# A change to a kernel

A Trainium2 kernel in raw Bass. Each change is traced through the code before it is run; then its result is given, and at the end why.

## The inputs

From the reference program:

~~~python
D_MODEL = 1024
BATCH = 1
SEQ = 256
DEPTH = 2
N_EVEN = (DEPTH + 1) // 2
N_ODD = DEPTH // 2
GLA_HEADS = 4
GLA_DK = 64
GLA_DV = 128
GLA_GATE_RANK = 16
GLA_GATE_TAU = 16.0
GLA_CHUNK = 64
DSA_HEADS = 4
DSA_HEAD_DIM = 128
IDX_HEADS = 8
IDX_DIM = 64
DSA_TOPK = 256
POOL_WINDOWS = (2, 4, 8, 16)
POOL_GROUPS = 4
POOL_CH = 128
SB_HEADS = 4
SB_HEAD_DIM = 128
BLOCK_Q = 128
ROPE_THETA = 10000.0
NORM_EPS = 1e-6
D_FF = ((8 * D_MODEL + 3 * 256 - 1) // (3 * 256)) * 256
AB_SPLITS = (GLA_HEADS * GLA_DK, GLA_HEADS * GLA_DK, GLA_HEADS * GLA_DV, GLA_GATE_RANK,
             GLA_HEADS * GLA_DV,
             DSA_HEADS * DSA_HEAD_DIM, DSA_HEADS * DSA_HEAD_DIM, DSA_HEADS * DSA_HEAD_DIM,
             IDX_HEADS * IDX_DIM, IDX_DIM, IDX_HEADS)
AB_IN = sum(AB_SPLITS)
D_MIX_AB = GLA_HEADS * GLA_DV + DSA_HEADS * DSA_HEAD_DIM
CD_SPLITS = (POOL_GROUPS * POOL_CH, SB_HEADS * SB_HEAD_DIM, SB_HEADS * SB_HEAD_DIM,
             SB_HEADS * SB_HEAD_DIM)
def setup_inputs(seed=0):
    out = dict(first_inputs(seed))
    for name, value in second_inputs(seed + 1).items():
        if name != "x":
            out[name + "_2"] = value
    return out
def setup_inputs(seed=0):
    import zlib
    import numpy as np
    out = dict(_drawn_inputs(seed))
    spreads = {}
    factors = {'gla_gate_b': 8.0,
     'dsa_q_norm': 5.413,
     'dsa_k_norm': 6.76,
     'sb_q_norm': 5.036,
     'sb_k_norm': 4.875,
     'lambda_q1_2': 6.035,
     'lambda_k1_2': 5.227,
     'lambda_q2_2': 2.91,
     'attn_subln_g_2': 4.968,
     'ffn_norm_g_2': 4.506,
     'final_norm_g_2': 2.716}
    for name, (base, spread) in spreads.items():
        noise = np.random.default_rng([zlib.crc32(name.encode()), seed]).standard_normal(out[name].shape)
        drawn = base * np.exp(spread * noise) if base else spread * noise
        out[name] = __import__('jax').numpy.asarray(drawn.astype(out[name].dtype))
    for name, factor in factors.items():
        out[name] = (out[name] * factor).astype(out[name].dtype)
    return out
~~~

## The kernel

This version passes the check below. Parts that the changes do not touch are left out, as marked.

~~~python
import math
import concourse.bass as bass
from concourse import mybir
from concourse.alu_op_type import AluOpType as ALU
F32 = mybir.dt.float32
F32R = mybir.dt.float32r
I32 = mybir.dt.int32
ACT = mybir.ActivationFunctionType
AX = mybir.AxisListType.X
T = 256
M = 16
L = T + M
# ... lines 13 to 21 left out
E_N = 16
CAP = 2 * L // E_N
# ... lines 24 to 30 left out
TILES = ((0, 128), (128, 128), (256, 16))
# ... lines 32 to 128 left out
        self.t, self.full, self.n, self.taken, self.before, self.done = t, full, n, taken, before, done
    def v(self, *shape):
        a = self.t[:, 0:math.prod(shape)]
        if len(shape) == 1:
            return a
        if len(shape) == 2:
            return a.rearrange("p (a b) -> p a b", b=shape[1])
        return a.rearrange("p (a b c) -> p a b c", b=shape[1], c=shape[2])
class Banks:
    def __init__(self, nc):
        self.t = [nc.alloc_psum_tensor(f"P{i}", [128, 512], F32) for i in range(NBANK)]
        self.full = [nc.alloc_semaphore(f"full{i}") for i in range(NBANK)]
        self.taken = [nc.alloc_semaphore(f"taken{i}") for i in range(NBANK)]
        self.n_full, self.n_taken = [0] * NBANK, [0] * NBANK
        self.turn, self.held, self.uses = 0, {}, {}
    def take(self, key, takers=1, hold=False):
        while self.turn % NBANK in self.held.values():
            self.turn += 1
        i = self.turn % NBANK
        self.turn += 1
        before = self.n_taken[i]
        self.n_full[i] += 1
        self.n_taken[i] += takers
        if hold:
            self.held[key] = i
        assert key not in self.uses, key
        self.uses[key] = Use(self.t[i], self.full[i], self.n_full[i], self.taken[i], before, self.n_taken[i])
        return self.uses[key]
# ... lines 157 to 163 left out
    def v(self, a, b):
        return self.t[:, 0:a * b].rearrange("p (a b) -> p a b", b=b)
# ... lines 166 to 169 left out
class Ring:
    def __init__(self, nc):
# ... lines 172 to 176 left out
        for j, key in enumerate(LOADS):
# ... lines 178 to 185 left out
    def take(self, *shape, at=None):
        n = math.prod(shape)
        o = self.at if at is None else at
        if at is None:
            self.at += n
        a = self.t[:, o:o + n]
        if len(shape) == 1:
            return a
        names = "abcd"[:len(shape)]
        spec = f"p ({' '.join(names)}) -> p {' '.join(names)}"
        return a.rearrange(spec, **{c: s for c, s in zip(names[1:], shape[1:])})
def flat(a):
    return a.rearrange("p a b -> p (a b)")
def bc(ap, *shape):
    return ap.to_broadcast([128, *shape])
SEMS = [
    "first_used", "vecs", "cols_in", "cond_in", "ones_in", "consts", "x", "pos", "narrow", "small", "gup", "later", "poolw", "ex0", "ex1", "ex2", "ex3", "ex4", "last0", "last1", "last2", "last3", "last4", "last5", "lastu0", "lastu1", "out",
    "czeros", "cols", "cond", "ada", "mod", "xr", "sa", "square", "squares", "ln", "rs", "lnsq", "hs", "hn",
    "swap", "angle", "trig", "g1one", "gate_a", "gate_d", "decay_a", "decay_d", "cosm", "rope", "qeke", "kdqd", "atzero", "score",
    "topk", "state", "nsq", "norm", "logit", "soft", "softmax", "silu_g", "mix",
# ... lines 206 to 212 stand in the diff
        sbt = nc.alloc_sbuf_tensor
        self.A, self.out = A, out
        self.sem = {n: nc.alloc_semaphore(n) for n in SEMS}
        with nc.sbuf_tensor("TAIL", [128, TAIL + SLOT], F32) as t:
            self.TAIL = t[:, TAIL:TAIL + SLOT]
        self.C = sbt("C", [128, CN], F32)
# ... lines 219 to 240 left out
        self.CC = flat(self.ab.OT[:, 2:4, :])
# ... lines 242 to 279 left out
        self.first = {x: Slot(t, self.sem[f"ex{i}"], 16, None) for i, (x, t) in enumerate(zip(keys, places))}
# ... lines 281 to 283 left out
    def cc(self, name, a=0, b=None):
        if name in LOFF:
            o, n = LOFF[name]
            return self.CL[:, o:o + n]
        o, n = COFF[name]
        return self.C[:, o + a:o + (n if b is None else b)]
# ... lines 290 to 335 left out
        self.m8 = [s.take(8), s.take(8)]
# ... lines 337 to 393 left out
class ExpertViews:
    def __init__(self, s):
        self.LG = s.take(L)
        self.AFF, self.MSK, self.SV = s.take(3, 16), s.take(3, 16), s.take(3, 16)
        self.mx, self.sm = s.take(3), s.take(3)
        self.WK = s.take(6 + L)
        self.m8 = s.take(8)
        self.OH = s.take(3, E_N * CAP)
        assert 4 + KC * L <= s.at, s.at
        self.GAIN, self.SEL, self.RQ = s.take(KC), s.take(16), s.take(3, 3)
# ... lines 404 to 407 left out
        self.OG, self.OGT, self.Y = s.take(3, E_N * 64), s.take(8, L), s.take(2, D)
        assert s.at <= o, s.at
        s.at = o
        self.XF = s.take(2, D, at=s.at)
        self.FT = s.take(3, D)
        self.XG = s.take(2, KC, CAP)
        s.at = 14336
# ... lines 415 to 421 stand in the diff
        self.ss, self.fr = s.take(2, 2), s.take(2, 4)
        assert s.at <= 21440, s.at
def pe_bank(nc, k, key, takers=1, hold=False):
    u = k.banks.take(key, takers, hold)
    if u.before:
        nc.tensor.wait_ge(u.taken, u.before)
    return u
def pe_busy(nc, k, u, n, cols=256):
    for _ in range(n):
        nc.tensor.matmul(u.t[:, 0:cols], k.cc("ones"), k.C[:, 0:cols], start=True, stop=True)
def pe_chunk(nc, k, key, wap, j, h, n, hn=None, busy=0):
    u = pe_bank(nc, k, key)
    pe_busy(nc, k, u, busy)
# ... lines 435 to 437 left out
        ins = nc.tensor.matmul(u.t[:, 0:n], wap[:, c, j * 128:(j + 1) * 128], h[:, c, :], start=c == 0, stop=c == KC - 1)
# ... lines 439 to 443 left out
        ins = nc.tensor.matmul(u.t[0:m, :], h[:, c, r:r + m], wap[:, c, :], start=c == 0, stop=c == KC - 1)
    ins.then_inc(u.full, 1)
    return u
class PeStat:
    def __init__(self, nc, k, name, c0):
        self.nc, self.k, self.name, self.c0, self.n, self.u = nc, k, name, c0, 0, None
    def upto(self, n):
# ... lines 451 to 453 left out
        while self.n < n:
            c = self.n
            nc.tensor.wait_ge(k.sem["square"], SQ[self.name] + c + 1)
            ins = nc.tensor.matmul(self.u.t[:, 0:L - c0], k.cc("ones"), k.H[:, c, c0:L], start=c == 0, stop=c == KC - 1)
# ... lines 458 to 461 left out
def pe_norm(nc, k, name, squares, sem, n):
# ... lines 463 to 465 left out
    nc.tensor.matmul(u.t[:, 0:m], k.cc("ones"), squares, start=True, stop=True).then_inc(u.full, 1)
def pe_out_stat(nc, k, name, c0):
    u = pe_bank(nc, k, ("rms", name))
    nc.tensor.wait_ge(k.sem["squares"], 6 * OUT_STATS.index(name) + 6)
    nc.tensor.matmul(u.t[:, 0:L - c0], k.cc("ones"), k.H[:, 0, c0:L], start=True, stop=False)
    nc.tensor.wait_ge(k.sem["square"], SQ[name] + KC)
    nc.tensor.matmul(u.t[:, 0:L - c0], k.cc("ones"), k.H[:, KC - 1, c0:L], start=False, stop=True).then_inc(u.full, 1)
# ... lines 473 to 482 left out
        ins = pe.matmul(u.t[:, 0:n], wl[:, m, :], mh[:, m, :], start=False, stop=m == KC - 1)
# ... lines 484 to 502 left out
def pe_ab(nc, k):
    pe, s, v, P, ring = nc.tensor, k.sem, k.ab, k.banks, k.ring
    ones = k.cc("ones")
# ... lines 506 to 559 left out
        ins = pe.matmul(u.t[:, 256 * i:256 * i + 256], v.G1[0:17, i * 128:(i + 1) * 128], k.GUP[0:17, :], start=True, stop=True)
# ... lines 561 to 573 left out
        ins = pe.transpose(u.v(2, 8)[:, i, :], v.IWR[0:8, i * 128:(i + 1) * 128], k.cc("ident")[0:8, 0:8])
# ... lines 575 to 689 left out
    def turned(i):
        LG = v.LG1 if i else v.LG0
# ... lines 692 to 743 left out
def pe_ffn(nc, k, layer):
    pe, s, v, P = nc.tensor, k.sem, k.ffn[layer], k.banks
# ... lines 746 to 759 left out
    def gate_up_first():
        uses = [pe_bank(nc, k, ("raw", layer, n), takers=2) for n in range(4)]
# ... lines 762 to 817 left out
def pe_cd(nc, k):
    pe, s, v, P, ring = nc.tensor, k.sem, k.cd, k.banks, k.ring
# ... lines 820 to 826 left out
    def first():
        uses = [pe_bank(nc, k, ("sq", j), takers=2) for j in range(4)]
        P.turn = P.held["ffn", 0, 0]
# ... lines 830 to 885 left out
    after = k.cc("after")
# ... lines 887 to 908 left out
def pe_diff(nc, k):
    pe, s, v, P, ring = nc.tensor, k.sem, k.diff, k.banks, k.ring
    def lam():
        u = pe_bank(nc, k, "lam")
        pe.wait_ge(s["lam_d"], 2)
        pe.matmul(u.t[:, 0:2], k.cc("ones"), v.LM[:, 0:2], start=True, stop=True).then_inc(u.full, 1)
# ... lines 915 to 924 left out
    def first():
        uses = [pe_bank(nc, k, ("q2", j)) for j in range(4)]
        P.turn = P.held["ffn", 1, 0]
# ... lines 928 to 985 left out
        for j, (kr, km) in enumerate(TILES):
# ... lines 987 to 1001 left out
        for j, (kr, km) in enumerate(TILES):
# ... lines 1003 to 1042 left out
def pe_experts(nc, k):
    pe, s, v, P, ring = nc.tensor, k.sem, k.ex, k.banks, k.ring
    ident, ones = k.cc("ident"), k.cc("ones")
    u = pe_bank(nc, k, "router")
    pe.wait_ge(s["routed"], 1)
    for c in range(KC):
        t, o = P["diff", "out", c], 32 * (c % 4)
        pe.wait_ge(t.taken, t.done)
# ... lines 1051 to 1056 stand in the diff
        pe.matmul(u.t[:, i:i + 1], k.HWC[:, r:r + 128], ones[:, 0:1], start=i == 0, stop=False, skip_group_check=True)
    pe.wait_ge(s["square"], SQ["ffn2"] + KC)
    for i, (r, m) in enumerate(TILES):
        ins = pe.matmul(u.t[0:m, i:i + 1], k.H[:, KC - 1, r:r + m], ones[:, 0:1], start=False, stop=True, skip_group_check=True)
    ins.then_inc(u.full, 1)
    u = pe_bank(nc, k, "route")
    t = P["router"]
    pe.wait_ge(t.taken, t.done)
    pe.wait_ge(s["sel"], 1)
    for i, (r, m) in enumerate(TILES):
        ins = pe.matmul(u.v(3, 16)[0:m, i, :], v.LG[:, r:r + m], v.SEL, start=True, stop=True)
    ins.then_inc(u.full, 1)
    def turn_tokens(i):
        r, m = TILES[i]
        for half in range(2):
            u = pe_bank(nc, k, ("tokens", i, half))
            for c in range(4):
                ins = pe.transpose(u.t[0:m, c * 128:(c + 1) * 128], k.X[:, half * 4 + c, r:r + m], ident)
# ... lines 1075 to 1112 stand in the diff
                                v.FT[0:m, i, o:o + 256], start=i == 0, stop=i == 2)
        ins.then_inc(u.full, 1)
    def turn_picks(e, half):
        t = P["picks", e, half]
        for q in range(2):
            u, r = pe_bank(nc, k, ("turned", e, 2 * half + q)), 64 * q
            if q == 0:
                pe_busy(nc, k, u, 1 if (e, half) == (0, 0) else 0)
                pe.wait_ge(t.taken, t.done)
            for c in range(2):
                o = 256 * half + 128 * c
                ins = pe.transpose(u.v(2, CAP)[:, c, :], v.XT[r:r + CAP, o:o + 128], ident[r:r + CAP, r:r + CAP])
            ins.then_inc(u.full, 1)
    def back_map(g):
        u = pe_bank(nc, k, ("back", g))
        for i, (r, m) in enumerate(TILES):
            pe.wait_ge(s["og"], i + 1)
            ins = pe.transpose(u.t[0:NP, r:r + m], v.OG[0:m, i, g * 128:g * 128 + NP], ident[0:m, 0:m])
        ins.then_inc(u.full, 1)
    def gate_up(e, i):
# ... lines 1133 to 1135 left out
        pieces = (e, i) == (E_N - 1, 3)
        if not pieces:
            pe.wait_ge(wu.sem, wu.n)
        if (e, i) == (0, 0):
            pe_busy(nc, k, u, 1)
# ... lines 1141 to 1162 left out
    def down(e, i, u):
# ... lines 1164 to 1169 left out
        for c in range(4):
# ... lines 1171 to 1174 left out
            pe.matmul(u.t[0:CAP, :], hs, w.v(4, 1024)[:, c, 0:512], start=first, stop=end)
            ins = pe.matmul(u.t[64:64 + CAP, :], hs, w.v(4, 1024)[:, c, 512:1024], start=first, stop=end)
            if e == 0 and c == 1:
                ins.then_inc(s["first_used"], 1)
        if i < 3:
            ins.then_inc(s["edown"], 1)
            w.left = (s["edown"], 3 * e + i + 1)
# ... lines 1182 to 1190 left out
    def turn_residual(i):
        t = P["comb", 6, KC - 1]
        pe.wait_ge(t.taken, t.done)
        for half in range(2):
            u = pe_bank(nc, k, ("fin", i, half), hold=True)
            for c in range(4):
                pe.matmul(u.t[:, c * 128:(c + 1) * 128], k.X[:, 4 * half + c, M + 128 * i:M + 128 * i + 128], ident,
                          start=c == 0, stop=False, skip_group_check=True)
    def combine_last():
        t = P["eo", E_N - 1]
        pe.wait_ge(t.taken, t.done)
        pe.wait_ge(P["back", 7].taken, P["back", 7].done)
        for i in range(2):
            for half in range(2):
# ... lines 1205 to 1212 stand in the diff
        if 1 <= e <= 8:
            back_map(e - 1)
        if e in COMBINE_AT:
            combine(COMBINE_AT[e])
        for i in range(1, 4):
# ... lines 1218 to 1223 stand in the diff
        turn_hidden(e, 3)
        if e < E_N - 1:
            pick(e + 1, 0)
            pick(e + 1, 1)
        for i in range(1, 4):
            down(e, i, u)
            if i == 2 and e < E_N - 1:
# ... lines 1231 to 1244 left out
def act_out(nc, u, dst, src, f=ACT.Copy, **kw):
    nc.scalar.wait_ge(u.full, u.n)
    nc.scalar.activation(dst, src, f, **kw).then_inc(u.taken, 1)
# ... lines 1248 to 1280 left out
def act_ab(nc, k, high):
    act, s, v, P = nc.scalar, k.sem, k.ab, k.banks
# ... lines 1283 to 1312 left out
    act.activation(flat(v.SIN), v.AN, ACT.Sin).then_inc(s["trig"], 1)
    act.wait_ge(s["angle"], 12)
    act.activation(flat(v.COS), v.AK, ACT.Sin).then_inc(s["trig"], 1)
# ... lines 1316 to 1402 left out
    for n, i in enumerate((1, 0)):
        LG = v.LG1 if i else v.LG0
        act.wait_ge(s["soft"], n + 1)
        for hd in range(4):
            act.activation(LG[:, hd, :], LG[:, hd, :], ACT.Exp, bias=v.mx[i][:, hd:hd + 1],
                           accum_out=v.sm[i][:, hd:hd + 1]).then_inc(s["logit"], 1)
# ... lines 1409 to 1422 left out
    act.activation(flat(v.RL), flat(v.RL), ACT.Silu).then_inc(s["silu_g"], 1)
# ... lines 1424 to 1496 left out
    act, s, v, P = nc.scalar, k.sem, k.ffn[layer], k.banks
# ... lines 1498 to 1543 left out
    act, s, v, P = nc.scalar, k.sem, k.cd, k.banks
# ... lines 1545 to 1552 left out
    act, s, v, P = nc.scalar, k.sem, k.diff, k.banks
# ... lines 1554 to 1563 left out
    act, s, v, P = nc.scalar, k.sem, k.cd, k.banks
# ... lines 1565 to 1648 left out
def act_diff(nc, k, split):
    act, s, v, P = nc.scalar, k.sem, k.diff, k.banks
# ... lines 1651 to 1657 left out
    def attend(hd):
# ... lines 1659 to 1661 left out
        for i, (r, m) in enumerate(TILES):
            act.wait_ge(s["amax"], 9 * hd + 3 * i + 3)
            for z in range(2):
                u = P["qk", hd, i, z]
                act.activation(v.PB[hd % 2][z][0:m, i, :], u.t[0:m, 0:L], ACT.Exp, scale=0.125, bias=v.mx[hd][0:m, i, z:z + 1],
                               accum_out=v.sm[hd][0:m, i, z:z + 1]).then_inc(u.taken, 1)
# ... lines 1668 to 1671 left out
        for j, (kr, km) in enumerate(TILES):
# ... lines 1673 to 1757 left out
def act_experts(nc, k):
    act, s, v, P = nc.scalar, k.sem, k.ex, k.banks
    act_out(nc, P["router"], v.LG, P["router"].t[:, 0:L])
    act_rms(nc, k, "ffn2", P["rms", "ffn2"].t[:, 0:3], D, v.RQ[:, 2, :])
    u, roots = P["route"], v.RQ[:, 0, :]
    act.wait_ge(u.full, u.n)
    act.wait_ge(s["rscaled"], 1)
    for i, (r, m) in enumerate(TILES):
        act.activation(v.AFF[0:m, i, :], u.v(3, 16)[0:m, i, :], ACT.Exp, bias=v.mx[0:m, i:i + 1], scale=roots[0:m, i:i + 1],
                       accum_out=v.sm[0:m, i:i + 1]).then_inc(s["rexp"] if i < 2 else u.taken, 1)
    def turn_tokens(i):
        m = TILES[i][1]
        for half in range(2):
            act_out(nc, P["tokens", i, half], v.FT[0:m, i, half * 512:half * 512 + 512], P["tokens", i, half].t[0:m, :],
# ... lines 1772 to 1777 stand in the diff
            act_out(nc, u, v.XT[0:CAP, 256 * half:256 * half + 256], u.t[0:CAP, 0:256])
    def gate(e, i):
        u = P["egu", e, i]
        act.wait_ge(u.full, u.n)
        if 4 * e + i >= 2:
            t = P["egu", e, i - 2] if i >= 2 else P["egu", e - 1, i + 2]
            act.wait_ge(t.taken, t.done)
        act.activation(v.SG[:, i % 2, :], u.t[0:CAP, :], ACT.Silu).then_inc(s["esilu"], 1)
    act_table(nc, SET_SILU)
    pick(0)
    for e in range(E_N):
        gate(e, 0)
        if 1 <= e <= 8:
            act_out(nc, P["back", e - 1], v.OGT[0:NP, e - 1, :], P["back", e - 1].t[0:NP, 0:L])
        for i in range(1, 4):
            gate(e, i)
        if e < E_N - 1:
# ... lines 1795 to 1797 left out
            pick(e + 1)
# ... lines 1799 to 1802 left out
        if e == 0:
            act.wait_ge(s["yzero"], 1)
# ... lines 1805 to 1807 left out
        act.activation(v.Y[r:r + CAP, g % 2, 0:512], u.t[0:CAP, :], ACT.Copy).then_inc(u.taken, 1)
    def squares(i, half):
        u, n = P["fin", i, half], 2 * i + half
        act.wait_ge(u.full, u.n)
        act.activation(k.HWC[:, 512 * n:512 * n + 512], u.t[:, :], ACT.Square, accum_out=v.ss[:, i, half:half + 1]).then_inc(u.taken, 1)
    def root(i):
        a = v.fr[:, i, 1:2]
        act.wait_ge(s["fin_rs"], 5 * i + 1)
        act.activation(a, v.fr[:, i, 0:1], ACT.Ln, bias=k.cc("eps"), scale=1.0 / D).then_inc(s["fin_root"], 1)
        act.wait_ge(s["fin_root"], 2 * i + 1)
        act.activation(a, a, ACT.Exp, scale=-0.5).then_inc(s["fin_root"], 1)
    def final(i):
        x = v.XF[:, i, 512:1024]
        act.wait_ge(s["weighed"], 2 * i + 2)
        act.wait_ge(s["fin_rs"], 5 * i + 5)
        act.activation(x, x, ACT.Identity, scale=v.fr[:, i, 3:4]).then_inc(s["final_a"], 1)
# ... lines 1824 to 1839 left out
def dve_rms_begin(nc, k, name, ps, n, r, v, a):
    i, s, u = RMS_AT[name], k.sem, k.banks["rms", name]
    nc.vector.wait_ge(s["ln"], 2 * i + 1)
    nc.vector.tensor_scalar(v, ps, 1.0 / n, EPS, ALU.mult, ALU.add).then_inc(u.taken, 1)
    nc.vector.wait_ge(s["ln"], 2 * i + 2)
    nc.vector.tensor_tensor(r, a, a, ALU.mult).then_inc(s["rs"], 1)
def dve_rms_end(nc, k, name, r, v, a):
# ... lines 1847 to 1851 left out
    nc.vector.scalar_tensor_tensor(out=r, in0=v, scalar=1.5, in1=a, op0=ALU.add, op1=ALU.mult).then_inc(s["rs"], 1)
# ... lines 1853 to 1874 left out
def dve_heads_refine(nc, k, name, bufs, src, weight, *half):
    s, dve = k.sem, nc.vector
    for z in half:
# ... lines 1878 to 1883 left out
        dve.scalar_tensor_tensor(out=r, in0=v, scalar=1.5, in1=a, op0=ALU.add, op1=ALU.mult).then_inc(s["rs"], 1)
        dve.wait_ge(s["rs"], rms_done(n))
        dve.scalar_tensor_tensor(out=x, in0=x, scalar=weight, in1=r, op0=ALU.mult, op1=ALU.mult).then_inc(s["norm"], 1)
def dve_rope(nc, k, n, dst, sw, tmp, sinv, swaps):
# ... lines 1888 to 1892 left out
    dve.tensor_tensor(dst, sw, tmp, ALU.add).then_inc(s["rope"], 1)
def dve_ada_sums(nc, k, n):
# ... lines 1895 to 1899 left out
    for g in range(4):
        src = w.v(4, D)[:, g, :]
        nc.vector.scalar_tensor_tensor(out=src, in0=src, scalar=1.0, in1=k.CB[:, :], op0=ALU.mult, op1=ALU.mult,
                                       accum_out=k.MOD[:, layer, 4 * i + g:4 * i + g + 1]).then_inc(k.sem["ada"], 1)
def dve_mod(nc, k, n):
# ... lines 1905 to 1907 left out
    nc.vector.tensor_tensor(m, m, k.vv("ada_b", o, o + 4), ALU.add).then_inc(k.sem["mod"], 1)
# ... lines 1909 to 1914 left out
def dve_adjusted(nc, k, layer, part):
    nc.vector.wait_ge(k.sem["mod"], max(ADA_AT[layer, 6 * part + 2], ADA_AT[layer, 6 * part + 3]) + 1)
    w = k.vv("ffn_norm" if part else "mix_norm", layer * 8, layer * 8 + 8)
    nc.vector.scalar_tensor_tensor(out=k.SA[:, 2 * layer + part, :], in0=k.MOD[:, layer, 24 * part + 8:24 * part + 16], scalar=1.0,
                                   in1=w, op0=ALU.add, op1=ALU.mult).then_inc(k.sem["sa"], 1)
# ... lines 1920 to 1930 left out
def dve_residual(nc, k, u, ps, c, c0, gate):
    xs = k.X[:, c, c0:L]
    if gate is None:
        nc.vector.tensor_tensor(xs, ps, xs, ALU.add).then_inc(u.taken, 1)
    else:
        nc.vector.scalar_tensor_tensor(out=xs, in0=ps, scalar=gate[:, c:c + 1], in1=xs, op0=ALU.mult, op1=ALU.add).then_inc(u.taken, 1)
def dve_squares(nc, k, stat, c, c0):
    s, done = k.sem, 6 * OUT_STATS.index(stat)
# ... lines 1939 to 1941 left out
    nc.vector.tensor_tensor(k.H[:, 0, c0:L], k.H[:, 0, c0:L], k.H[:, c - 1, c0:L], ALU.add).then_inc(s["squares"], 1)
def dve_mix_low(nc, k, name, mix, *chunks):
    mh, ml = k.mix_parts(name)
    for n, c in enumerate(chunks):
        nc.vector.wait_ge(k.sem["mixhi"], MIX_AT[name] + n + 1)
        nc.vector.tensor_tensor(ml[:, c, :], mix[:, c, :], mh[:, c, :].bitcast(F32), ALU.subtract).then_inc(k.sem["mixlo"], 1)
def dve_out_low(nc, k, name, i):
# ... lines 1949 to 1951 left out
    nc.vector.tensor_tensor(w.out(w.r, c), w.out(w.t, c), k.out_high(name, i).bitcast(F32), ALU.subtract).then_inc(k.sem["outlo"], 1)
def dve_raw_low(nc, k, layer, c):
    s, v = k.sem, k.ffn[layer]
    nc.vector.wait_ge(s["rawhi"], 9 * layer + c + 2)
    nc.vector.scalar_tensor_tensor(out=v.RAW[:, 1, c, 0:T], in0=k.X[:, c, M:L], scalar=k.SA[:, 2 * layer + 1, c:c + 1],
                                   in1=v.RAW[:, 0, c, 0:T].bitcast(F32), op0=ALU.mult, op1=ALU.subtract).then_inc(s["rawlo"], 1)
def dve_out_proj(nc, k, name, n, c0, gate, stat, low=None):
    layer = {"ab": 0, "cd": 1}.get(name)
    if layer is not None:
# ... lines 1961 to 1963 left out
        nc.vector.tensor_tensor(v.RAW[:, 1, :, T:T + 2], bc(k.shift(layer, 1).rearrange("p (a b) -> p a b", b=1), KC, 2),
                                v.RAW[:, 0, :, T:T + 2].bitcast(F32), ALU.subtract).then_inc(s["rawlo"], 1)
# ... lines 1966 to 1977 left out
def dve_ab(nc, k, low):
    dve, s, v, P = nc.vector, k.sem, k.ab, k.banks
# ... lines 1980 to 1987 left out
    dve.tensor_scalar(kk, an, 1.0 / (2 * math.pi), MAGIC, ALU.mult, ALU.add).then_inc(s["angle"], 1)
    dve.wait_ge(s["angle"], 4)
    dve.tensor_scalar(kk, kk, -MAGIC, None, ALU.add).then_inc(s["angle"], 1)
    rest = 2 * math.pi
    for i in range(4):
# ... lines 1993 to 1996 left out
        dve.scalar_tensor_tensor(out=an, in0=kk, scalar=-part, in1=an, op0=ALU.mult, op1=ALU.add).then_inc(s["angle"], 1)
# ... lines 1998 to 2003 left out
    dve.tensor_scalar(kk, kk, -1.0, math.pi / 2, ALU.mult, ALU.add).then_inc(s["angle"], 1)
# ... lines 2005 to 2009 left out
    def mod(i):
        u = P["ada_t", i]
        dve.wait_ge(u.full, u.n)
        dve.tensor_tensor(k.MOD[:, 0, 4 * i:4 * i + 4], u.t[:, 0:4], k.vv("ada_b", 4 * i, 4 * i + 4), ALU.add).then_inc(u.taken, 1)
    def adjusted(h):
# ... lines 2015 to 2017 left out
        dve.scalar_tensor_tensor(out=k.SA[:, 0, a:b], in0=k.MOD[:, 0, 8 + a:8 + b], scalar=1.0, in1=k.vv("mix_norm", a, b),
                                 op0=ALU.add, op1=ALU.mult).then_inc(s["sa"], 1)
# ... lines 2020 to 2131 left out
    for n, i in enumerate((1, 0)):
        LG, nk = (v.LG1 if i else v.LG0), 128 * (i + 1)
# ... lines 2134 to 2144 left out
    for n, i in enumerate((1, 0)):
        LG = v.LG1 if i else v.LG0
# ... lines 2147 to 2191 left out
def dve_ffn(nc, k, layer, low, split):
    dve, s, v, P = nc.vector, k.sem, k.ffn[layer], k.banks
# ... lines 2194 to 2209 left out
    for i in range(12):
        if i < 11:
            for j in range(2):
# ... lines 2213 to 2217 left out
                if f < 2:
# ... lines 2219 to 2224 left out
                    dve.scalar_tensor_tensor(out=v.HF[:, f, :], in0=v.RG[:, 2 * f + 1, :], scalar=v.RB[:, 2 * f + 1, :],
                                             in1=v.SG[:, f, :], op0=ALU.add, op1=ALU.mult).then_inc(s["rawrow"], 1)
# ... lines 2227 to 2236 left out
                dve.tensor_tensor(v.HR[:, f % NHD, 1, :], v.HF[:, f % 2, :], v.HR[:, f % NHD, 0, :].bitcast(F32),
                                  ALU.subtract).then_inc(s["hid"], 1)
# ... lines 2239 to 2257 left out
def dve_cd(nc, k, low):
    dve, s, v, P = nc.vector, k.sem, k.cd, k.banks
# ... lines 2260 to 2266 left out
    def low_of(name, j):
        w, n = k.ring[name], CD_AT[name, j]
        dve.wait_ge(s["cdhi"], n + 1)
        if name == "sv":
            a, b = 1024 * j, 1024 * j + 1024
            dve.tensor_tensor(w.r[:, a:b], w.t[:, a:b], k.ring["sk"].r[:, a:b].bitcast(F32), ALU.subtract).then_inc(s["cdlo"], 1)
            return
        dve.tensor_tensor(w.out(w.r, j), w.out(w.t, j), v.UH[:, n % CD_PLACES].bitcast(F32), ALU.subtract).then_inc(s["cdlo"], 1)
# ... lines 2275 to 2280 left out
    for c in range(KC):
        dve.wait_ge(s["xhi"], c + 1)
        dve.tensor_tensor(v.XL[:, c, :], k.HX[:, c, :], v.XH[:, c, :].bitcast(F32), ALU.subtract).then_inc(s["xlo"], 1)
# ... lines 2284 to 2299 left out
    for g in range(4):
# ... lines 2301 to 2304 left out
        dve.tensor_tensor(v.W4[g][:, :, M:L], p[:, :, M:L], p[:, :, M - o:L - o], ALU.add).then_inc(s["pool"], 1)
        prev = v.W4[g]
    for hd in range(4):
        dve.wait_ge(s["sabs"], 3 * hd + 3)
        dve.scalar_tensor_tensor(out=v.LB[:, hd, :], in0=v.Z[:, hd, :], scalar=0.0, in1=v.AB[:, hd, :], op0=ALU.min,
                                 op1=ALU.subtract).then_inc(s["lsig"], 1)
        dve.wait_ge(s["lsig"], 4 * hd + 1)
        dve.tensor_tensor(v.Z[:, hd, :], v.LB[:, hd, :], v.Z[:, hd, :], ALU.subtract).then_inc(s["lsig"], 1)
# ... lines 2313 to 2318 left out
    for hd in range(4):
        u = P["stick", hd]
        dve.wait_ge(u.full, u.n)
        dve.tensor_tensor(v.LB[:, hd, :], u.t[:, 0:384], v.LB[:, hd, :], ALU.add).then_inc(u.taken, 1)
# ... lines 2323 to 2325 left out
        dve.tensor_tensor(x, x, v.U[:, hd, M:L], ALU.subtract).then_inc(s["pool"], 1)
# ... lines 2327 to 2335 left out
def dve_diff(nc, k, split):
    dve, s, v, P = nc.vector, k.sem, k.diff, k.banks
    LM = v.LM
    def low(c):
# ... lines 2340 to 2342 left out
        dve.scalar_tensor_tensor(out=v.HL[:, c, :], in0=k.X[:, c, :], scalar=k.vv("mix2", c, c + 1), in1=v.HH[:, c, :].bitcast(F32),
                                 op0=ALU.mult, op1=ALU.subtract).then_inc(s["dhl"], 1)
# ... lines 2345 to 2361 left out
    dve.scalar_tensor_tensor(out=LM[:, 0:1], in0=LM[:, 2:3], scalar=LAM0, in1=LM[:, 3:4], op0=ALU.add, op1=ALU.subtract).then_inc(s["lam_d"], 1)
    def rope(name, src, j, n):
# ... lines 2364 to 2370 left out
        dve.tensor_tensor(src[:, j, :], x, v.bufs[j % 2][:, 0, 0:L], ALU.add).then_inc(s["drope"], 1)
    def attend(hd):
# ... lines 2373 to 2381 left out
        for i, (r, m) in enumerate(TILES):
# ... lines 2383 to 2393 left out
            dve.scalar_tensor_tensor(out=P0[0:m, i, :], in0=P0[0:m, i, :], scalar=sm[0:m, i, 0:1], in1=P1[0:m, i, :],
                                     op0=ALU.mult, op1=ALU.subtract).then_inc(s["asoft"], 1)
# ... lines 2396 to 2415 left out
    def convolve(j):
# ... lines 2417 to 2419 left out
        for t in (1, 2):
            dve.wait_ge(s["conv"], 4 * j + t)
            dve.scalar_tensor_tensor(out=v.CX[:, j, :], in0=v.U[:, j, t:L + t], scalar=cv[:, t, j:j + 1], in1=v.CX[:, j, :],
                                     op0=ALU.mult, op1=ALU.add).then_inc(s["conv"], 1)
# ... lines 2424 to 2469 left out
        convolved(j)
    groups = k.cc("ident").rearrange("p (g e) -> p e g", e=32)[:, 0:16, :]
    dve.tensor_reduce(k.ex.SEL, groups, AX, ALU.add).then_inc(s["sel"], 1)
    dve_mix_low(nc, k, "diff", v.MIX, *range(KC))
    dve_out_low(nc, k, "diff", 0)
# ... lines 2475 to 2480 stand in the diff
    dve.wait_ge(s["wkzero"], 2)
    for a, b, m in ((0, 2, 128), (2, 3, TILES[2][1])):
        dve.tensor_reduce(v.mx[0:m, a:b], u.v(3, 16)[0:m, a:b, :], AX, ALU.max, negate=True).then_inc(s["rmax"], 1)
    dve_rms_end(nc, k, "ffn2", roots, v.RQ[:, 1, :], v.RQ[:, 2, :])
    dve.wait_ge(s["rs"], rms_done("ffn2"))
    dve.wait_ge(s["rmax"], 2)
    dve.tensor_tensor(v.mx, v.mx, roots, ALU.mult).then_inc(s["rscaled"], 1)
    for i, (r, m) in enumerate(TILES):
        if i < 2:
            dve.wait_ge(s["rexp"], i + 1)
        else:
            dve.wait_ge(u.taken, u.done)
# ... lines 2493 to 2515 stand in the diff
        for half in range(2):
            take_pick(e, half)
    def take_pick(e, half):
        u = P["picks", e, half]
        dve.wait_ge(u.full, u.n)
        dve.tensor_copy(v.XT[64:64 + CAP, 256 * half:256 * half + 256], u.t[64:64 + CAP, 0:256]).then_inc(u.taken, 1)
    def gather_picks(e):
        for q in range(4):
            u = P["turned", e, q]
            dve.wait_ge(u.full, u.n)
# ... lines 2526 to 2548 stand in the diff
        if n >= 2:
            t = P["eturn", e, i - 2] if i >= 2 else P["eturn", e - 1, i + 2]
            dve.wait_ge(t.full, t.n)
        dve.tensor_tensor(v.HT[:, i % 2, :], u.t[64:64 + CAP, :], v.SG[:, i % 2, :], ALU.mult).then_inc(u.taken, 1)
    def turned(e, i):
# ... lines 2554 to 2558 left out
        dve.tensor_copy(v.HD[e % 2][:, 4 * i:4 * i + 4, :], u.v(4, CAP)).then_inc(u.taken, 1)
    def combine(g):
        for c in range(KC):
            u = P["comb", g, c]
            dve.wait_ge(u.full, u.n)
            if c == 0:
                t = P["diff", "out", KC - 1] if g == 0 else P["comb", g - 1, KC - 1]
                dve.wait_ge(t.taken, t.done)
# ... lines 2567 to 2576 stand in the diff
            pick(e + 1)
            gather_picks(e + 1)
        u, g, r = P["eo", e], e // 2, 64 * (e % 2)
        dve.wait_ge(u.full, u.n)
        if e == 0:
            dve.wait_ge(s["yzero"], 1)
# ... lines 2583 to 2585 left out
        dve.tensor_copy(v.Y[r:r + CAP, g % 2, 512:1024], u.t[64:64 + CAP, :]).then_inc(u.taken, 1)
    def weighed(i, half):
        u = P["fin", i, half]
        dve.wait_ge(u.taken, u.done)
        dve.tensor_tensor(v.XF[:, i, half * 512:half * 512 + 512], u.t[:, :], k.CB[:, half * 512:half * 512 + 512], ALU.mult).then_inc(s["weighed"], 1)
    def sums(i):
        f, n = v.fr[:, i, :], 5 * i
        for half in range(2):
            u = P["fin", i, half]
            dve.wait_ge(u.taken, u.done)
        dve.tensor_tensor(f[:, 0:1], v.ss[:, i, 0:1], v.ss[:, i, 1:2], ALU.add).then_inc(s["fin_rs"], 1)
        dve.wait_ge(s["fin_rs"], n + 1)
        dve.tensor_scalar(f[:, 2:3], f[:, 0:1], 1.0 / D, EPS, ALU.mult, ALU.add).then_inc(s["fin_rs"], 1)
    def root(i):
        f, n = v.fr[:, i, :], 5 * i
        dve.wait_ge(s["fin_root"], 2 * i + 2)
        dve.tensor_tensor(f[:, 3:4], f[:, 1:2], f[:, 1:2], ALU.mult).then_inc(s["fin_rs"], 1)
        dve.wait_ge(s["fin_rs"], n + 3)
        dve.scalar_tensor_tensor(out=f[:, 2:3], in0=f[:, 2:3], scalar=-0.5, in1=f[:, 3:4], op0=ALU.mult, op1=ALU.mult).then_inc(s["fin_rs"], 1)
        dve.wait_ge(s["fin_rs"], n + 4)
        dve.scalar_tensor_tensor(out=f[:, 3:4], in0=f[:, 2:3], scalar=1.5, in1=f[:, 1:2], op0=ALU.add, op1=ALU.mult).then_inc(s["fin_rs"], 1)
    def final(i):
        x = v.XF[:, i, 0:512]
        dve.wait_ge(s["weighed"], 2 * i + 1)
        dve.wait_ge(s["fin_rs"], 5 * i + 5)
        dve.tensor_scalar(x, x, v.fr[:, i, 3:4], None, ALU.mult).then_inc(s["final_d"], 1)
    dve.wait_ge(s["fin_in"], 16)
# ... lines 2613 to 2633 left out
    pool, s, v, P = nc.gpsimd, k.sem, k.ab, k.banks
# ... lines 2635 to 2663 left out
    pool, s, v, P = nc.gpsimd, k.sem, k.cd, k.banks
# ... lines 2665 to 2668 left out
def pool_diff(nc, k):
    pool, s, v, P = nc.gpsimd, k.sem, k.diff, k.banks
# ... lines 2671 to 2681 left out
    pool.tensor_tensor(k.WS, k.WS, gain.rearrange("p (c a) -> p c a", a=1).to_broadcast([128, KC, SMALL]), ALU.mult).then_inc(s["routed"], 1)
    pool.tensor_copy(k.ex.GAIN, gain).then_inc(s["routed"], 1)
def pool_experts(nc, k):
    pool, s, v, P = nc.gpsimd, k.sem, k.ex, k.banks
    pool.wait_ge(P["rms", "ffn2"].full, P["rms", "ffn2"].n)
    pool.memset(v.WK[0:16, 0:6], 2.0).then_inc(s["wkzero"], 1)
    pool.memset(v.mx, 0.0).then_inc(s["wkzero"], 1)
    u = P["egu", 0, 3]
    pool.wait_ge(u.full, u.n)
    pool.memset(v.Y[32:64, :, :], 0.0).then_inc(s["yzero"], 1)
    pool.wait_ge(s["yzero"], 1)
    pool.memset(v.OG.rearrange("p a b -> p (a b)"), 0.0).then_inc(s["ogzero"], 1)
    pool.wait_ge(s["onehot"], 6)
    pool.wait_ge(s["ogzero"], 1)
    for i, (r, m) in enumerate(TILES):
        o = v.OH[0:m, i, :].rearrange("p (e s) -> p e s", s=CAP)
        af = v.AFF[0:m, i, :].rearrange("p (e a) -> p e a", a=1).to_broadcast([m, E_N, CAP])
        pool.tensor_tensor(v.OG[0:m, i, :].rearrange("p (e s) -> p e s", s=64)[:, :, 0:CAP], o, af, ALU.mult).then_inc(s["og"], 1)
# ... lines 2700 to 2709 left out
def sync_program(nc, k):
    sp, s, A, P = nc.sync, k.sem, k.A, k.banks
# ... lines 2712 to 2723 left out
    sp.dma_start(k.C[:, 0:CFIRST], A["consts"][:, 0:CFIRST]).then_inc(s["ones_in"], 16)
# ... lines 2725 to 2732 left out
    sp.dma_start(k.C[:, CFIRST:CN], A["consts"][:, CFIRST:CN]).then_inc(s["consts"], 16)
# ... lines 2734 to 2799 left out
    for e in range(E_N):
# ... lines 2801 to 2805 left out
        if e == 5:
            sp.wait_ge(*k.first["g", 3, 0].left)
            sp.dma_start(k.CB[:, :], A["fin"].broadcast_to([128, D])).then_inc(s["fin_in"], 16)
# ... lines 2809 to 2817 left out
    for i, n, first in ((2, 2, 0), (3, 4, 2)):
        w = k.ring["d", E_N - 1, i]
        sp.wait_ge(*w.prev.left)
        for c in range(n):
            a, b = SLOT // n * c, SLOT // n * (c + 1)
            sp.dma_start(w.t[:, a:b], A["w_down_2"][E_N - 1, i][:, a:b]).then_inc(s[f"last{first + c}"], 16)
    od, XF = k.out.rearrange("(i t) f -> t i f", t=128), k.ex.XF
    for i in range(2):
        sp.wait_ge(s["final_d"], i + 1)
# ... lines 2827 to 2931 left out
~~~

## The check

Each version is built for the chip and then run in the instruction-level simulator with its race detector on. The run must end, and the outputs must be finite and agree with the reference within bounds. A version can fail by a data race, a semaphore race, a deadlock, NaN or inf, wrong values, a read of memory that it has not written, or a refusal by the build. The simulator fills memory that was never written with NaN and refuses most reads of bytes that still belong to an earlier tile.

## Change 1, to the kernel above

~~~diff
--- before.py
+++ after.py
@@ -206,7 +206,7 @@
     "mixhi", "mixlo", "outhi", "outlo", "rawhi", "rawlo", "rawrow", "hh", "hl", "hi", "lo", "unit", "silu", "hidhi", "hid",
     "xa", "xhi", "xlo", "cdhi", "cdlo", "sqb", "uzero", "sabs", "sexp", "lsig", "stick", "pzero", "pool",
     "split_hi", "split_lo", "dhh", "dhl", "rooted", "rooted_t", "cxs", "lam_d", "dcos", "drope", "amax", "asoft", "osq", "osub", "onorm", "czero", "conv",
-    "routed", "sel", "wkzero", "rscaled", "rmax", "rexp", "raff", "rtop", "rmask", "rank", "onehot", "ogzero", "og", "yzero", "esilu", "edown", "fin_in", "fin_rs", "fin_root", "weighed", "final_d", "final_a",
+    "routed", "sel", "wkzero", "rscaled", "rmax", "rexp", "raff", "rtop", "rmask", "rank", "above", "onehot", "ogzero", "og", "yzero", "esilu", "edown", "fin_in", "fin_rs", "fin_root", "weighed", "final_d", "final_a",
 ]
 class Kit:
     def __init__(self, nc, A, out):
@@ -415,7 +415,7 @@
         self.EX.append(s.take(SLOT, at=s.at))
         s.at += SLOT
         odd = s.take(16, CAP)
-        hidden = s.take(2, 512)
+        hidden = self.hidden = s.take(2, 512)
         self.HT, self.SG = hidden[0:CAP], hidden[64:64 + CAP]
         self.XT = s.take(512)
         self.HD = [s.take(16, CAP), odd]
@@ -1051,6 +1051,11 @@
         a, n = KC * L + SMALL * c, 2 * SMALL if c < 4 else SMALL
         ins = pe.matmul(u.t[o:o + n, 0:L], k.HWC[:, a:a + n], k.X[:, c, :], start=c < 4, stop=c >= 4)
     ins.then_inc(u.full, 1)
+    u = pe_bank(nc, k, "not_after")
+    for o, m in ((0, 128), (128, 128), (256, 16)):
+        pe.matmul(u.t[:, o:o + m], ones, ident[:, 0:m], start=True, stop=True)
+    pe.matmul(u.t[:, L:L + 128], k.cc("before"), ident, start=True, stop=False)
+    pe.matmul(u.t[:, L:L + 128], ident, ident, start=False, stop=True).then_inc(u.full, 1)
     u = pe_bank(nc, k, ("rms", "ffn2"))
     pe.wait_ge(s["squares"], 6 * OUT_STATS.index("ffn2") + 6)
     for i, (r, m) in enumerate(TILES):
@@ -1075,38 +1080,54 @@
             ins.then_inc(u.full, 1)
     turn_tokens(0)
     turn_tokens(1)
+    u = pe_bank(nc, k, "first_row")
+    for i, (r, m) in enumerate(TILES):
+        pe.wait_ge(s["raff"], 2 * i + 2)
+        ins = pe.transpose(u.t[:, r:r + m], v.AFF[0:m, i, 0:1].to_broadcast([m, 128]), ident[0:m, 0:m])
+    ins.then_inc(u.full, 1)
+    turn_tokens(2)
     u = pe_bank(nc, k, "affinity")
     for i, (r, m) in enumerate(TILES):
-        pe.wait_ge(s["raff"], 2 * i + 2)
         ins = pe.transpose(u.t[0:16, r:r + m], v.AFF[0:m, i, :], ident[0:m, 0:m])
     ins.then_inc(u.full, 1)
-    turn_tokens(2)
-    u = pe_bank(nc, k, "picked")
-    pe_busy(nc, k, u, 11)
-    pe.wait_ge(s["rtop"], 10)
-    for i, (r, m) in enumerate(TILES):
-        ins = pe.transpose(u.v(3, 16)[0:m, i, :], v.WK[0:16, 6 + r:6 + r + m], ident[0:16, 0:16])
-    ins.then_inc(u.full, 1)
-    u = pe_bank(nc, k, "rank")
-    pe_busy(nc, k, u, 1)
-    t = P["picked"]
-    pe.wait_ge(t.taken, t.done)
-    for i, (r, m) in enumerate(TILES):
-        for j in range(i + 1):
-            km = TILES[j][1]
-            lt = k.cc("before")[0:km, 0:m] if j == i else ones[0:km, 0:m]
-            ins = pe.matmul(u.v(3, 16)[0:m, i, :], lt, v.MSK[0:km, j, :], start=j == 0, stop=j == i)
-    ins.then_inc(u.full, 1)
-    for i in range(3):
-        for half in range(2):
-            t = P["tokens", i, half]
-            pe.wait_ge(t.taken, t.done)
+    def picked():
+        u = pe_bank(nc, k, "picked")
+        pe.wait_ge(s["rtop"], 10)
+        for i, (r, m) in enumerate(TILES):
+            ins = pe.transpose(u.v(3, 16)[0:m, i, :], v.WK[0:16, 6 + r:6 + r + m], ident[0:16, 0:16])
+        ins.then_inc(u.full, 1)
+    def ranks():
+        u = pe_bank(nc, k, "rank")
+        t = P["picked"]
+        pe.wait_ge(t.taken, t.done)
+        for i, (r, m) in enumerate(TILES):
+            for j in range(i + 1):
+                km = TILES[j][1]
+                lt = k.cc("before")[0:km, 0:m] if j == i else ones[0:km, 0:m]
+                ins = pe.matmul(u.v(3, 16)[0:m, i, :], lt, v.MSK[0:km, j, :], start=j == 0, stop=j == i)
+        ins.then_inc(u.full, 1)
+    def first_picks():
+        fill = pe_bank(nc, k, "fill", takers=0)
+        uses = [pe_bank(nc, k, ("picks", 0, half), takers=2) for half in range(2)]
+        pe_busy(nc, k, fill, 3)
+        for i, (r, m) in enumerate(TILES):
+            for half in range(2):
+                t = P["tokens", i, half]
+                pe.wait_ge(t.taken, t.done)
+            pe.wait_ge(s["onehot"], i + 1)
+            for half, u in enumerate(uses):
+                for q in range(2):
+                    o = 512 * half + 256 * q
+                    ins = pe.matmul(u.t[64 * q:64 * q + CAP, 0:256], v.OH[0:m, i, 0:CAP], v.FT[0:m, i, o:o + 256],
+                                    start=i == 0, stop=i == 2)
+                if i == 2:
+                    ins.then_inc(u.full, 1)
+            if i < 2:
+                pe_busy(nc, k, fill, 1)
     def pick(e, half):
         u = pe_bank(nc, k, ("picks", e, half), takers=2)
-        if (e, half) == (0, 0):
-            pe_busy(nc, k, u, 1)
         for i, (r, m) in enumerate(TILES):
-            pe.wait_ge(s["onehot"], i + 1 + 3 * min(e, 1))
+            pe.wait_ge(s["onehot"], i + 4)
             for q in range(2):
                 o = 512 * half + 256 * q
                 ins = pe.matmul(u.t[64 * q:64 * q + CAP, 0:256], v.OH[0:m, i, e * CAP:(e + 1) * CAP],
@@ -1205,8 +1226,7 @@
                 u = P["fin", i, half]
                 pe.matmul(u.t[:, :], v.OGT[0:NP, 7, M + 128 * i:M + 128 * i + 128], v.Y[0:NP, 1, half * 512:half * 512 + 512],
                           start=False, stop=True, skip_group_check=True).then_inc(u.full, 1)
-    pick(0, 0)
-    pick(0, 1)
+    first_picks()
     turn_picks(0, 0)
     for e in range(E_N):
         gate_up(e, 0)
@@ -1218,6 +1238,10 @@
             if e == E_N - 1 and i < 3:
                 turn_residual(i - 1)
             gate_up(e, i)
+            if (e, i) == (0, 1):
+                picked()
+            if (e, i) == (0, 2):
+                ranks()
             turn_hidden(e, i - 1)
         u = pe_bank(nc, k, ("eo", e), takers=2, hold=True)
         down(e, 0, u)
@@ -1772,6 +1796,7 @@
                     scale=roots[0:m, i:i + 1])
     for i in range(3):
         turn_tokens(i)
+    act_out(nc, P["affinity"], v.WK[0:16, 6:6 + L], P["affinity"].t[0:16, 0:L])
     def pick(e):
         for half in range(2):
             u = P["picks", e, half]
@@ -2475,6 +2500,9 @@
     dve_out_proj(nc, k, "diff", L, 0, None, "ffn2")
 def dve_experts(nc, k):
     dve, s, v, P = nc.vector, k.sem, k.ex, k.banks
+    t, not_after = P["not_after"], v.OH[:, 0, CAP:CAP + L + 128]
+    dve.wait_ge(t.full, t.n)
+    dve.tensor_copy(not_after, t.t[:, 0:L + 128]).then_inc(t.taken, 1)
     u, t, roots = P["route"], P["rms", "ffn2"], v.RQ[:, 0, :]
     dve_rms_begin(nc, k, "ffn2", t.t[:, 0:3], D, roots, v.RQ[:, 1, :], v.RQ[:, 2, :])
     dve.wait_ge(u.full, u.n)
@@ -2493,23 +2521,54 @@
         dve.reciprocal(v.sm[0:m, i:i + 1], v.sm[0:m, i:i + 1]).then_inc(s["raff"], 1)
         dve.wait_ge(s["raff"], 2 * i + 1)
         dve.tensor_scalar(v.AFF[0:m, i, :], v.AFF[0:m, i, :], v.sm[0:m, i:i + 1], None, ALU.mult).then_inc(s["raff"], 1)
-    u = P["affinity"]
-    dve.wait_ge(u.full, u.n)
-    dve.tensor_copy(v.WK[0:16, 6:6 + L], u.t[0:16, 0:L]).then_inc(u.taken, 1)
-    dve.wait_ge(u.taken, u.done)
-    for n in range(5):
-        if n:
-            dve.wait_ge(s["rtop"], 2 * n)
-        dve.max(v.m8[0:16, :], v.WK[0:16, :]).then_inc(s["rtop"], 1)
-        dve.wait_ge(s["rtop"], 2 * n + 1)
-        dve.match_replace(v.WK[0:16, :], v.m8[0:16, :], v.WK[0:16, :], -1.0).then_inc(s["rtop"], 1)
-    u = P["picked"]
-    dve.wait_ge(u.full, u.n)
-    for i, (r, m) in enumerate(TILES):
-        dve.tensor_scalar(v.MSK[0:m, i, :], u.v(3, 16)[0:m, i, :], 0.0, None, ALU.is_lt).then_inc(s["rmask"] if i < 2 else u.taken, 1)
-    t, u = u, P["rank"]
+    t, u, above, upto = P["not_after"], P["first_row"], v.RQ[:, 1, :], v.RQ[:, 2, :]
+    junk = flat(v.hidden)
+    def larger(i):
+        m = TILES[i][1]
+        dve.scalar_tensor_tensor(out=(v.LG, junk[:, 0:L], junk[:, L:2 * L])[i][0:m, :], in0=u.t[0:m, 0:L], scalar=v.AFF[0:m, i, 0:1], in1=not_after[0:m, 0:L], op0=ALU.is_gt,
+                                 op1=ALU.mult, accum_out=above[0:m, i:i + 1]).then_inc(s["above"], 1)
+    def equal(i):
+        r, m = TILES[i]
+        out = (junk[:, 2 * L:2 * L + 128], junk[:, 2 * L + 128:2 * L + 384], v.OH[:, 1, CAP:CAP + L])[i]
+        ins = dve.scalar_tensor_tensor(out=out[0:m, :], in0=u.t[0:m, 0:r + m], scalar=v.AFF[0:m, i, 0:1],
+                                       in1=not_after[0:m, L - r:L + m], op0=ALU.is_equal, op1=ALU.mult, accum_out=upto[0:m, i:i + 1])
+        ins.then_inc(s["above"] if i < 2 else u.taken, 1)
+    def first_hot(i):
+        m = TILES[i][1]
+        if i < 2:
+            dve.wait_ge(s["above"], 2 * i + 2)
+        else:
+            dve.wait_ge(s["above"], 5)
+            dve.wait_ge(u.taken, u.done)
+        dve.scalar_tensor_tensor(out=v.OH[0:m, i, 0:CAP], in0=k.cc("iota")[0:m, :], scalar=above[0:m, i:i + 1],
+                                 in1=upto[0:m, i:i + 1].to_broadcast([m, CAP]), op0=ALU.subtract,
+                                 op1=ALU.is_equal).then_inc(s["onehot"], 1)
     dve.wait_ge(u.full, u.n)
     dve.wait_ge(t.taken, t.done)
+    dve.wait_ge(s["raff"], 6)
+    larger(0)
+    equal(0)
+    larger(1)
+    first_hot(0)
+    equal(1)
+    larger(2)
+    first_hot(1)
+    equal(2)
+    first_hot(2)
+    def top():
+        u = P["affinity"]
+        dve.wait_ge(u.taken, u.done)
+        for n in range(5):
+            if n:
+                dve.wait_ge(s["rtop"], 2 * n)
+            dve.max(v.m8[0:16, :], v.WK[0:16, :]).then_inc(s["rtop"], 1)
+            dve.wait_ge(s["rtop"], 2 * n + 1)
+            dve.match_replace(v.WK[0:16, :], v.m8[0:16, :], v.WK[0:16, :], -1.0).then_inc(s["rtop"], 1)
+    def masks():
+        u = P["picked"]
+        dve.wait_ge(u.full, u.n)
+        for i, (r, m) in enumerate(TILES):
+            dve.tensor_scalar(v.MSK[0:m, i, :], u.v(3, 16)[0:m, i, :], 0.0, None, ALU.is_lt).then_inc(s["rmask"] if i < 2 else u.taken, 1)
     def weighed_by(n, part, m):
         return v.GAIN[:, n * part:n * (part + 1)].rearrange("p (a b) -> p a b", b=1).to_broadcast([128, n, m])
     def pick(e):
@@ -2526,23 +2585,24 @@
             dve.tensor_tensor(v.XG[:, e % 2, 2 * q:2 * q + 2, :], u.v(2, CAP), weighed_by(2, q, CAP),
                               ALU.mult).then_inc(u.taken, 1)
     def one_hot(a, b):
+        t, u = P["picked"], P["rank"]
+        dve.wait_ge(u.full, u.n)
+        dve.wait_ge(t.taken, t.done)
         for i, (r, m) in enumerate(TILES):
-            if a == 0:
-                dve.scalar_tensor_tensor(out=v.SV[0:m, i, :], in0=u.v(3, 16)[0:m, i, :], scalar=1.0, in1=v.MSK[0:m, i, :],
-                                         op0=ALU.add, op1=ALU.mult).then_inc(s["rank"] if i < 2 else u.taken, 1)
-                if i < 2:
-                    dve.wait_ge(s["rank"], i + 1)
-                else:
-                    dve.wait_ge(u.taken, u.done)
+            dve.scalar_tensor_tensor(out=v.SV[0:m, i, :], in0=u.v(3, 16)[0:m, i, :], scalar=1.0, in1=v.MSK[0:m, i, :],
+                                     op0=ALU.add, op1=ALU.mult).then_inc(s["rank"] if i < 2 else u.taken, 1)
+            if i < 2:
+                dve.wait_ge(s["rank"], i + 1)
+            else:
+                dve.wait_ge(u.taken, u.done)
             o = v.OH[0:m, i, a * CAP:b * CAP].rearrange("p (e s) -> p e s", s=CAP)
             io = k.cc("iota")[0:m, :].rearrange("p (a s) -> p a s", a=1).to_broadcast([m, b - a, CAP])
             sv = v.SV[0:m, i, a:b].rearrange("p (e a) -> p e a", a=1).to_broadcast([m, b - a, CAP])
             dve.tensor_tensor(o, io, sv, ALU.is_equal).then_inc(s["onehot"], 1)
-    one_hot(0, 1)
     pick(0)
     dve.wait_ge(s["routed"], 2)
     gather_picks(0)
-    one_hot(1, E_N)
+    top()
     def hidden(e, i):
         u, n = P["egu", e, i], 4 * e + i
         dve.wait_ge(s["esilu"], n + 1)
@@ -2567,10 +2627,14 @@
             dve_residual(nc, k, u, u.t[:, 0:L], c, 0, None)
     for e in range(E_N):
         hidden(e, 0)
+        if e == 0:
+            masks()
         if e in COMBINE_AT:
             combine(COMBINE_AT[e])
         for i in range(1, 4):
             hidden(e, i)
+            if (e, i) == (0, 2):
+                one_hot(1, E_N)
             turned(e, i - 1)
         turned(e, 3)
         if e < E_N - 1:
~~~

### Trace

1. The hunks, in order.
 - SEMS gains "above".
 - `self.hidden` names the existing [128, 2, 512] buffer behind HT and SG.
 - pe_experts gains bank "not_after", 400 columns.
 - Bank "first_row" is added ahead of "affinity". "picked" and "rank" become functions. first_picks takes "fill" with `takers=0` and the two picks banks.
 - The picks calls are replaced by first_picks(). picked() follows gate_up(0,1) and ranks() follows gate_up(0,2).
 - ACT now copies affinity into WK.
 - DVE copies not_after into OH[:, 0, 34:434], then runs larger/equal/first_hot. top, masks and one_hot move later.

2. not_after in PSUM. CAP = 2*272/16 = 34 and L = 272. Columns 0:128, 128:256 and 256:272 receive ones.T @ ident, which is all ones. Columns 272:400 receive before.T with start=True, then the identity with start=False. The Trainium skill says start clears written bits over the bank, not data; the three finished pieces need no later accumulation, and the last pair is adjacent. `lt = k.cc("before")[0:km, 0:m]` used as lhsT makes before[k, m] one for k < m, so column 272+c is one for c <= p. The contents are right.

3. Does the copy into OH land on live diff data? LG+AFF+MSK+SV+mx+sm+WK+m8 = 272+144+6+278+8 = 708 columns, so OH covers 708 to 2340. The assertion `4 + KC * L <= s.at` puts 2180 columns in the region reused from before. The copy waits for not_after.full, which PE posts after the router group, the same point after which ACT writes LG nearby. MATMULs complete in program order, so PE's earlier reads are over. The rest of the layout is in omitted lines; nothing printed opposes it.

4. Rank arithmetic for expert 0. first_row transposes a broadcast AFF column, so row p holds every token's affinity. larger counts greater values over 272 columns. equal uses `not_after[0:m, L - r:L + m]`: widths 128, 256, 272, with ones for earlier tiles and the triangle for its own. The sum above+upto is a 1-based rank, and `iota - above == upto` matches the old iota == rank+1. Slots are now in affinity order, but OG is built from the same OH, so the permutation is consistent. OH[:, 1, 34:306] and junk ranges 0:272, 272:544, 544:672, 672:928 are disjoint and lie within 1024.

5. Counts of "above": larger0=1, equal0=2, larger1=3, equal1=4, larger2=5. first_hot(0) waits 2, first_hot(1) waits 4, first_hot(2) waits 5 plus first_row.taken. All increments come from DVE, whose queue the skill gives as strict FIFO. Each read of an accumulator is therefore preceded by a wait on its producer. "onehot" reaches 3 from first_hot and 6 from one_hot(1, E_N), matching `i + 4` in pick and the pool's wait of 6.

6. WK: ACT writes columns 6:278 and top waits for affinity.taken. The pool's memset of 0:6 was awaited through `dve.wait_ge(s["wkzero"], 2)`. LG as an output for larger(0): its PE reader is the route group, whose full DVE has waited for. These close.

7. Cross-engine order of the moved blocks. PE: gate_up(0,1), picked (rtop 10), gate_up(0,2), ranks (picked.taken). DVE: top, hidden(0,0), masks, hidden(0,1), hidden(0,2), one_hot. masks needs picked, which needs only top; one_hot needs ranks, issued after gate_up(0,2). The order by itself has no cycle.

8. Bank accounting of "fill". pe_bank calls `k.banks.take(key, takers, hold)`. In take: `self.n_full[i] += 1` is unconditional, and `self.n_taken[i] += takers` adds 0. Is there an increment of fill.full? first_picks runs `pe_busy(nc, k, fill, 3)` and `pe_busy(nc, k, fill, 1)` twice. pe_busy's only line is `nc.tensor.matmul(..., start=True, stop=True)` with no then_inc. The only then_inc in first_picks is `ins.then_inc(u.full, 1)` with u from `uses`, the picks banks. So fill's increment is counted but never made.

9. Consequence in numbers. Let bank i have n_full = F, with F real increments, before fill. fill takes F+1 and posts nothing. The next user of bank i receives n = F+2, while its single then_inc raises full to F+1. Its consumer waits `u.full >= u.n`, F+2. Could a later use supply the missing count? That use's pe_bank waits for taken to reach the stuck user's takers, which the blocked consumer never gives. Nor can another bank help, as each has its own semaphore.

10. Is bank i reused? fill is taken without hold, so the turn does not skip it. After it come picks, turned, egu, eturn, picked, rank, eo and comb banks over 16 experts. NBANK is in an omitted line, but PSUM has 8 banks, so the rotation returns within expert 0. Each of these later groups has a consumer waiting on full, such as `act.wait_ge(u.full, u.n)` in gate. The earlier pe_busy callers used a bank whose real group then posted full; fill has no such group.

11. Weighing. The new accesses in steps 2 to 7 close on printed waits. The uncounted full of fill is certain on every schedule: the next tenant's consumer on ACT or DVE blocks, then PE blocks on a later bank or semaphore. The forecast is a hang early in expert 0.

Verdict before the run: it deadlocks (chance of passing: 4 in 100).

### Result

The version deadlocked.

~~~text
DeadlockException: Deadlock detected!
simulate(): machine quiescent with 18 timeline(s) still parked — deadlock:
  Core 0: PE waits for ACT, ACT waits for PE.
  Core 0: PE is stuck at I-5945 (Matmult, kernel.py:1182): taken1 (Sem247) is 40 and must be >= 41. ACT I-10292 (Activation, kernel.py:1833) would add 1, but comes 10 instructions after I-10275, where ACT is stuck; 48 more instructions would add to it.
  Core 0: ACT
~~~

## Trying a fix

Steps 8 to 10 found it: `fill` raises `n_full`, but no `then_inc` posts it. The message fits: PE at kernel.py:1182 has `taken1` at 40 and needs 41, while ACT is parked at I-10275, ahead of I-10292. Its own wait is cut off; likely it is the unreachable full count.

~~~diff
--- before.py
+++ after.py
@@ -1123,6 +1123,8 @@
                 if i == 2:
                     ins.then_inc(u.full, 1)
-            if i < 2:
+            if i == 0:
                 pe_busy(nc, k, fill, 1)
+            if i == 1:
+                pe.matmul(fill.t[:, 0:256], ones, k.C[:, 0:256], start=True, stop=True).then_inc(fill.full, 1)
     def pick(e, half):
         u = pe_bank(nc, k, ("picks", e, half), takers=2)
~~~

The last fill matmul now posts the one full count that `take` reserved, so the next tenant's count becomes reachable. The increment follows the wait on the previous taker and precedes the next tenant on PE, and `takers=0` still matches no reader. The patch adds no matmul and no space. The remaining risk is a race or overlap in the part of the moved ranking code behind the stop, `one_hot(1, E_N)` and what uses it, which the early stop hid; its printed waits appear to close. Chance of passing: 79 in 100.

The patched version passed the check.

The run confirms that the one missing `full` post was the fault and that no second one stood behind it in the simulator; the patched version was not run on a chip. The patch cures it: `fill.full` gets the count that `take` charges. It swaps one filler matmul for an equal one, adds no wait and gives up no part of the change. The post could also sit on an earlier `fill` matmul.

## Why change 1 failed

Each `take` runs `self.n_full[i] += 1`, so every bank use owes one increment of that bank's `full`, whatever `takers` says. The rule is the code's own count.

Before the change, `pe_busy` filled only a bank whose real group then posted `full`, as in "picked", "rank" and `("picks", 0, 0)`. The change gave the filler a bank of its own and so lost that post.

A chip would hang too, since nothing else in the printed code supplies the increment (not run).

The trace in hindsight. The forecast was right. Steps 8 and 9 decided it and hold: the first finds `fill` counted in `n_full` and never posted, the second carries the shortfall to the next tenant. Step 10 named no printed line for `NBANK`, but its claim holds: each bank is a `[128, 512]` F32 tensor, one whole 2 KiB bank, so there are at most 8, and expert 0 makes more than eight takes after `fill` (four "egu", four "eturn", "picked", "rank" and "eo" alone). Step 3's layout also leaned on left-out lines. The order in step 11, a consumer blocked first and PE after it, agrees with PE waiting for ACT and ACT for PE. The patched version leaves the rank arithmetic, the "above" counts and the moved blocks of steps 2 to 7 as they were, and it passed, which supports their closings in the simulator.

To carry over. When a change takes a bank only for filler work, check that some instruction posts every count that the allocator charges for it, here `full`, even where no reader is declared.
